# A change to a kernel

A Trainium2 kernel in raw Bass. Each change is traced through the code before it is run; then its result is given, and at the end why.

## The inputs

From the reference program:

~~~python
D_MODEL = 2048
BATCH = 1
SEQ = 256
DEPTH = 1
N_MIXERS = 2
HEAD_DIM = 128
GDN_QK_HEADS = D_MODEL // HEAD_DIM
GDN_V_HEADS = 2 * GDN_QK_HEADS
GDN_CONV = 4
GDN_CHUNK = 64
GDN_DQK = GDN_QK_HEADS * HEAD_DIM
GDN_DV = GDN_V_HEADS * HEAD_DIM
GDN_CONV_CH = 2 * GDN_DQK + GDN_DV
GDN_IN = GDN_CONV_CH + GDN_DV + 2 * GDN_V_HEADS
NSA_Q_HEADS = D_MODEL // HEAD_DIM
NSA_KV_HEADS = NSA_Q_HEADS // 4
NSA_GROUP = NSA_Q_HEADS // NSA_KV_HEADS
N_BRANCH = 3
CMP_LEN = 32
CMP_STRIDE = 16
SLC_LEN = 64
SLC_TOP = 16
WINDOW = 512
NSA_QBLOCK = 64
NSA_DQ = NSA_Q_HEADS * HEAD_DIM
NSA_DKV = NSA_KV_HEADS * HEAD_DIM
NSA_IN = NSA_DQ + 6 * NSA_DKV + NSA_Q_HEADS * N_BRANCH
_FF_RAW = -(-8 * D_MODEL // 3)
D_FF = -(-_FF_RAW // 256) * 256
ROPE_THETA = 10000.0
POS_OFFSET_MAX = 32768
LN_EPS = 1e-5
NORM_EPS = 1e-6
ALPHA_DN = (2 * DEPTH) ** 0.25
BETA_DN = (8 * DEPTH) ** -0.25
CHUNK = 64
CONV_WIDTH = D_MODEL
CONV_K = 3
SSM_WIDTH = D_MODEL // 2
SSM_GROUP = 16
SSM_STATE = 64
def setup_inputs(seed=0):
    out = dict(first_inputs(seed))
    for name, value in second_inputs(seed + 1).items():
        if name != "x":
            out[name + "_2"] = value
    return out
def setup_inputs(seed=0):
    import zlib
    import numpy as np
    out = dict(_drawn_inputs(seed))
    spreads = {}
    factors = {'mod_b': 4.884,
     'ln_b': 3.617,
     'gdn_norm_w': 3.353,
     'norm_g_2': 5.887,
     'a_re_2': 64.0,
     'a_im_2': 64.0,
     'log_dt_2': 64.0,
     'b_re_2': 64.0,
     'b_im_2': 64.0,
     'c_re_2': 64.0,
     'c_im_2': 64.0,
     'b_glu_2': 200.0,
     'final_g_2': 22.039,
     'd_skip_2': 4.817,
     'w_glu_2': 7.005,
     'w_out_b_2': 4.262}
    for name, (base, spread) in spreads.items():
        noise = np.random.default_rng([zlib.crc32(name.encode()), seed]).standard_normal(out[name].shape)
        drawn = base * np.exp(spread * noise) if base else spread * noise
        out[name] = __import__('jax').numpy.asarray(drawn.astype(out[name].dtype))
    for name, factor in factors.items():
        out[name] = (out[name] * factor).astype(out[name].dtype)
    return out
~~~

## The kernel

This version passes the check below. Parts that the changes do not touch are left out, as marked.

~~~python
import math
from contextlib import ExitStack
import concourse.bass as bass
import concourse.mybir as mybir
F32 = mybir.dt.float32
F32R = mybir.dt.float32r
ALU = mybir.AluOpType
ACT = mybir.ActivationFunctionType
P = 128
T = 256
TT = T // P
D = 2048
KD = D // P
NH = 32
NQK = 16
NIT = NQK // 2
VH = 4
GQ, GK, GV, GZ, GB, GA = 0, 2048, 4096, 8192, 12288, 12320
FF = 5632
KF = FF // P
PAIRS = 32
ALPHA = 2.0 ** 0.25
LN_EPS = 1e-5
EPS = 1e-6
LEVELS = (2, 4, 8, 16, 32)
BIG = -1.0e30
V_MODB, V_C, V_FG = 0, 96, 112
V_LNG, V_LNB, V_NG, V_CW2 = 128, 160, 192, 208
V_CW = 256
V_NW, V_BGLU, V_DSK = 512, 513, 521
V_ROWS = (128, 128, 128, 128, 17)
def order(*names):
    return {n: i + 1 for i, n in enumerate(names)}
# ... lines 34 to 40 stand in the diff
LN_QSCALE = -0.5 * math.log(128.0)
N_VEC = 12
NCH = 24
N_GDN = NCH * (NIT + 1)
RING = 3
PAUSE = (1, 4)
CK_FF = 40
CK_FB = CK_FF + 16
CK_FD = CK_FB + 24 * (KF // 4 - 1)
CK_HYB = CK_FD + 8
CK_MIX = CK_HYB + 32
CK_GA = CK_MIX + 128
CK_GLU = CK_GA + 8
CK_TAIL = CK_GLU + 8
CK_LAST = CK_TAIL + 3 * 28
CK_O = CK_LAST + 20
CK_END = CK_O + 32
AHEAD = 3
W_GDN = 128 * (NIT + 1)
def out_chunk(t):
    if t < 8:
        return t // 4, 12 + t % 4, t % 4 == 3
    return 2 + (t - 8) // 16, (t - 8) % 16, (t - 8) % 16 == 15
FIRST = [(g, 2 * c + i) for c in range(4) for g in range(3) for i in range(2)]
def chunk_of(g, n):
    return FIRST[n] if isinstance(g, int) and g == 0 else (n // 8, n % 8)
def gdn_bytes(g, n):
    return sum(32 if chunk_of(g, m)[0] == 0 else 16 for m in range(n % 4, n + 1, 4))
C_V, C_BG, C_CG, C_ZA, C_U, C_ZB, C_GA, C_GB = 0, 2048, 4096, 6144, 8192, 9216, 10240, 12288
MAGIC = 12582912.0
LN2_HI = 0.693359375
LN2_LO = math.log(2.0) - LN2_HI
TURN = (6.28125, 0.0019350051879882812, 2 * math.pi - 6.28125 - 0.0019350051879882812)
AO0 = 2
N_CST = 1 + 4 + 1 + 1 + 7
A0 = {"vec": 2, "cond": 3, "x3": 7, "beta": 8, "sp": 10, "tok": 13}
V0 = {"cw": 1, "gc": 2, "tok": 3}
MOD_SEQ = [c + 4 * i for c in range(4) for i in range(2)]
def build(nc, A, out):
    ctx = ExitStack()
    with ctx:
        def sb(name, shape, dt=F32):
            return ctx.enter_context(nc.sbuf_tensor(name, shape, dt))
        def sem(name):
            return ctx.enter_context(nc.semaphore(name))
        ident = sb("ident", [P, P])
        ones = sb("ones", [P, P])
        mneg = sb("mneg", [P, P])
        m1t = sb("m1t", [P, P])
        masks = sb("masks", [P, 6, P])
        msk = {s: masks[:, i, :] for i, s in enumerate(LEVELS + (64,))}
        vc = sb("vc", [P, 640])
        modt = sb("modt", [P, 96])
        cst = sb("cst", [P, 4])
        sc1p = sb("sc1p", [P, KD])
        condt = sb("condt", [P, KD])
        x_at = nc.sbuf_base
        xT = sb("xT", [P, KD, T])
        h_at = nc.sbuf_base
        sb("hT", [P, KD, T])
        wr_at = nc.sbuf_base
        wr = sb("wr", [P, 10, 1024])
        ARENA = 31900
        arena_at = nc.sbuf_base
        arena = sb("arena", [P, ARENA])
        at = [0]
        def take(*shape):
            n = 1
            for s in shape:
                n *= s
            v = arena[:, at[0]:at[0] + n]
            at[0] += n
            assert at[0] <= ARENA, at
            names = "abcd"[:len(shape)]
            return v.rearrange(f"p ({' '.join(names)}) -> p {' '.join(names)}",
                               **{k: s for k, s in zip(names[:-1], shape[:-1])}) if len(shape) > 1 else v
        oT = take(NH, T)
        xtok = oT[:, 0:16, :].rearrange("p a b -> p (a b)").rearrange("p (t n) -> p t n", t=TT)
        vstage = oT[:, 16:19, :].rearrange("p a b -> p (a b)")[:, 0:640].rearrange("p (t n) -> p t n", t=5)
        mw = [take(4, 512) for _ in range(2)]
        acc = take(2, 512)
        acc2 = mw[0][:, 0:2, :]
        mod_at = [at[0] + 2048 * i for i in range(3)]
# ... lines 124 to 129 left out
        tb_at = at[0]
# ... lines 131 to 134 left out
        db_at = at[0]
        dTb = take(8, P)
        lTb = take(8, P)
        mod_at.append(at[0])
        aTb = take(8, P)
        vtok = take(8, P)
        kg_at = at[0]
# ... lines 142 to 172 left out
        at[0] = 0
# ... lines 174 to 177 left out
        lnb_at = at[0]
# ... lines 179 to 181 left out
        assert at[0] == A1
        at[0] = B2
# ... lines 184 to 195 left out
        small_at = at[0]
# ... lines 197 to 203 left out
        at[0] = -(-at[0] // 8) * 8
        wx_at = at[0]
# ... lines 206 to 213 left out
        at[0] = 0
# ... lines 215 to 217 left out
        ya_at = at[0]
        yaT = take(KD, T)
        assert at[0] <= A1
        at[0] = B1
# ... lines 222 to 225 left out
        cg_at = at[0]
        cgb = take(4, T)
        cvb = take(4, T)
        m_at = at[0]
# ... lines 230 to 234 left out
        gb_at = at[0]
        ucur = [take(T) for _ in range(2)]
        assert at[0] <= small_at and gb_at + 4 * T <= small_at
# ... lines 238 to 244 left out
        at[0] = 0
        glu = take(8, T)
        gat = take(4, T)
        assert at[0] <= ya_at
        at[0] = gb_at
# ... lines 250 to 276 left out
        s_v = sem("s_v")
# ... lines 278 to 479 left out
        def _(pool):
# ... lines 481 to 510 left out
            def row_load(it):
                rows = gate_rows.rearrange("h (c t) -> c h t", c=TT)[:, bass.ds(it * VH, VH), :]
                for c in range(TT):
                    pool.dma_start(rowb[:, c], rows[c].unsqueeze(0).broadcast_to([P, VH, P])).then_inc(s_row, 16)
            def batch(it, o_low=None):
                if o_low:
                    o_low(1)
                for t in range(2):
                    mod_load(it * 8 + 32, t)
                for t in range(1, 22):
                    if o_low and t < 6:
                        o_low(t + 1)
                    low(it + 1, t + 2)
                    if t == 7 and not o_low:
                        pool.wait_ge(s_v, it * len(VO) + VO["dt"])
                        row_load(it + 1)
                    if t == 4:
                        mod_load(it * 8 + 32, 2)
                    if t >= 8 and t % 2 == 0 and t <= 16:
                        mod_load(it * 8 + 32, t // 2 - 1)
                if not o_low:
                    for t in range(RING):
                        low(it + 2, t)
# ... lines 534 to 540 left out
            pool.sem_inc(s_low, 4)
# ... lines 542 to 555 left out
            pool.wait_ge(s_v, NIT * len(VO))
# ... lines 557 to 602 left out
            pool.sem_inc(s_tab, 1)
# ... lines 604 to 617 left out
        def _(pe):
# ... lines 619 to 646 left out
            pe.sem_inc(s_pk, RING)
            pe.sem_inc(s_ck, 4)
# ... lines 649 to 718 left out
            def delta(it):
                bp, bv, ba = it * len(PEO), it * len(VO), it * len(AO)
                def V(name): pe.wait_ge(s_v, bv + VO[name])
                def Ac(name): pe.wait_ge(s_a, ba + AO0 + AO[name])
                pe.wait_ge(s_sq1, it + 1)
                pe.wait_ge(s_v, bv)
# ... lines 725 to 735 left out
                V("qkn")
# ... lines 737 to 749 left out
                V("u2")
# ... lines 751 to 761 left out
                V("at")
# ... lines 763 to 765 left out
                for s in LEVELS:
# ... lines 767 to 830 left out
                pe.wait_ge(s_acc, it * 8 + 40)
# ... lines 832 to 894 left out
            for t in range(CK_FF):
# ... lines 896 to 905 left out
                if t == 4:
                    pe.wait_ge(s_v, NIT * len(VO))
# ... lines 908 to 952 left out
            def down(j, per, c, it):
                pe.wait_ge(s_hg, it + 1)
                for n in range(4):
                    pe.wait_ge(s_dn, it * 4 + (n + 1))
# ... lines 957 to 992 left out
            pe.sem_inc(s_yp, 8)
# ... lines 994 to 1040 left out
        def _(act):
# ... lines 1042 to 1101 left out
            def delta(it):
                bp, bv = it * len(PEO), it * len(VO)
                def PEw(name): act.wait_ge(s_pe, bp + PEO[name])
                def V(name): act.wait_ge(s_v, bv + VO[name])
# ... lines 1106 to 1129 left out
                for s in LEVELS:
# ... lines 1131 to 1174 left out
            def beside(j, taps=True):
                steps = delta(j)
                for t in range(1, 24):
                    if t < 6 and not taps:
# ... lines 1179 to 1181 left out
                    elif taps:
# ... lines 1183 to 1186 left out
                    if t == 8 and taps:
                        tap(j + 1, 0)
                    if t == 16 and taps:
# ... lines 1190 to 1194 left out
            def turn(j, more=None):
# ... lines 1196 to 1200 left out
                act.wait_ge(s_v, j * len(VO) + VO["og"])
# ... lines 1202 to 1226 left out
            act.wait_ge(s_v, NIT * len(VO))
# ... lines 1228 to 1274 left out
            def gates(j, per, c, it):
                used(j, per, c)
                if not isinstance(it, int):
                    act.wait_ge(s_hm, it)
# ... lines 1279 to 1294 left out
            for sem in (s_uz, s_uz, s_za, s_gb):
                act.sem_inc(sem, 1)
# ... lines 1297 to 1359 left out
            act.sem_inc(s_sq, 1)
# ... lines 1361 to 1364 left out
        def _(dve):
# ... lines 1366 to 1398 left out
                m.then_inc(s_h1, 1)
                dve.wait_ge(s_h2, c + 1)
                x4, h4, l4 = (b[:, 4 * c:4 * c + 4, :].rearrange("p a b -> p (a b)") for b in (xT, h_s[0], h_s[1]))
                v.tensor_tensor(l4, x4, h4.bitcast(F32), ALU.subtract).then_inc(s_h3, 1)
            def mod_half(base, t, half):
                if half == 0:
                    dve.wait_ge(s_mw[t % 2], base * 8 + (16 * (t // 2 + 1) - 8 * 32))
                for k in range(2 * half, 2 * half + 2):
                    kk = (t % 4) * 4 + k
                    dst = acc[:, (t // 4) % 2, :]
                    if kk == 0:
                        m = v.tensor_scalar(dst, mw[t % 2][:, k, :], condt[:, kk:kk + 1], None, ALU.mult)
                    else:
                        m = stt(out=dst, in0=mw[t % 2][:, k, :], scalar=condt[:, kk:kk + 1], in1=dst,
                                op0=ALU.mult, op1=ALU.add)
                    if k < 3:
                        link(m)
                if half == 1:
                    m.then_inc(s_acc, 1)
                    dve.wait_ge(s_acc, base + t + 1)
            dve.wait_ge(s_a0, A0["cond"])
            def gate_weights():
                dve.wait_ge(s_wb1, 1)
                v.tensor_tensor(wb[1][:, 0:1024], wba, wb[0][:, 0:1024].bitcast(F32), ALU.subtract)
                v.tensor_tensor(wb[1][:, 1024:NWB], wba[:, 0:96], wb[0][:, 1024:NWB].bitcast(F32), ALU.subtract)\
                    .then_inc(s_wb2, 1)
            for i in range(8):
                if i >= 2:
                    dve.wait_ge(s_p0, 6 + i - 2)
                hook = None
                if i == 1:
                    hook = gate_weights
                elif i and i % 2 == 0:
                    hook = lambda i=i: hidden_first(i // 2 - 1)
                mod_first(i, hook)
            hidden_first(3)
            dve.wait_ge(s_vv, 96)
            restart()
            cwv = vc[:, V_CW:V_CW + 256].rearrange("p (a t) -> p a t", a=4)
            def taps(g):
                link(v.tensor_copy(cwc[:, :, 0:2], cwv[:, :, bass.ds(g * 2, 2)]))
                link(v.tensor_copy(cwc[:, :, 2:4], cwv[:, :, bass.ds(g * 2 + 16, 2)]))
                return v.tensor_copy(cwc[:, :, 4:8], cwv[:, :, bass.ds(g * 4 + 32, 4)])
            taps(0).then_inc(s_v0, 1)
            dve.wait_ge(s_a0, A0["sp"])
            gxv = lambda r: gx[0:NH, r, :]
            link(stt(out=gxv(1), in0=aT[0:NH], scalar=0.0, in1=bT[0:NH], op0=ALU.max, op1=ALU.add))
            link(v.tensor_scalar(gxv(1), gxv(1), alog[0:NH, 2:3], -1.0, ALU.mult, ALU.mult))
            link(v.memset(gxv(0), 1.0))
            for c in range(TT):
                link(v.tensor_tensor_scan(gx[0:NH, 3, c * P:(c + 1) * P], gx[0:NH, 0, c * P:(c + 1) * P],
                                          gx[0:NH, 1, c * P:(c + 1) * P], 0.0, ALU.mult, ALU.add))
            v.tensor_scalar(gx[0:NH, 0, 0:P], gx[0:NH, 3, 0:P], -1.0, gx[0:NH, 3, P - 1:P], ALU.mult, ALU.add)\
                .then_inc(s_v0, 1)
            dve.wait_ge(s_a0, A0["tok"])
            v.tensor_scalar(tk[:, 5, :], tk[:, 4, :], -1.0, None, ALU.mult).then_inc(s_v0, 1)
            def conv(g, grp):
                for sh in range(1, 4):
                    if sh == 1:
                        dve.wait_ge(s_cv, g * 8 + 4 * grp + 4)
                    for n in range(4):
                        tile = grp * 4 + n
                        m = stt(out=pend[:, tile, sh:T], in0=pg[grp][:, n * T:(n + 1) * T - sh],
                                scalar=cwc[:, 3 - sh, tile:tile + 1], in1=pend[:, tile, sh:T],
                                op0=ALU.mult, op1=ALU.add)
                    if sh < 3:
                        link(m)
                    else:
                        m.then_inc(s_cd, 1)
                    yield
            def bc_heads(m):
                return m[:].unsqueeze(1).broadcast_to([P, 8, P])
            def delta(it, mods):
                bp, ba, bv = it * len(PEO), it * len(AO), it * len(VO)
                def PEw(name): dve.wait_ge(s_pe, bp + PEO[name])
                def Ac(name): dve.wait_ge(s_a, ba + AO0 + AO[name])
                def done(m): m.then_inc(s_v, 1)
                restart()
                dve.wait_ge(s_v0, V0["tok"])
                dve.wait_ge(s_qk, it + 1)
# ... lines 1479 to 1488 stand in the diff
                        n = c * VH + h
                        m = stt(out=dTb[:, n, :], in0=rowb[:, c, h], scalar=tkc[:, c, h:h + 1], in1=mneg[:],
                                op0=ALU.subtract, op1=ALU.min)
# ... lines 1492 to 1497 stand in the diff
                for c in range(TT):
                    for h in range(VH):
                        n, b = c * VH + h, c * 2 + h // 2
                        m = stt(out=lTb[:, n, :], in0=pd[0][:, b * P:(b + 1) * P], scalar=tkc[:, 2 + c, h:h + 1],
                                in1=dTb[:, n, :], op0=ALU.mult, op1=ALU.mult)
                done(m)
                dve.wait_ge(s_v, bv + VO["lt"])
                link(v.tensor_tensor(Ub, lTb, bc_heads(m1t), ALU.mult))
                done(v.tensor_tensor(Ub, bc_heads(ident), Ub, ALU.subtract))
                for b in range(4):
                    m = v.tensor_tensor(aTb[:, 2 * b:2 * b + 2, :],
                                        pd[0][:, 512 + b * P:512 + (b + 1) * P].unsqueeze(1).broadcast_to([P, 2, P]),
                                        dTb[:, 2 * b:2 * b + 2, :], ALU.mult)
                done(m)
                yield
                par = 0
                Xf, Tf, Uf = (b.rearrange("p a b -> p (a b)") for b in (Xb, Tb, Ub))
                for s in LEVELS:
                    PEw(f"x{s}")
                    done(v.tensor_tensor(Xb, pd[par][:].rearrange("p (a b) -> p a b", b=P), bc_heads(msk[s]), ALU.mult))
                    par ^= 1
                    yield
                    PEw(f"tx{s}")
                    done(v.tensor_tensor(Tf, Tf, pd[par][:], ALU.subtract))
                    if s == 2:
                        pass
                    par ^= 1
                    par ^= 1
                    yield
                PEw("x64")
                done(v.tensor_tensor(Xb, pd[par][:].rearrange("p (a b) -> p a b", b=P), bc_heads(msk[64]), ALU.mult))
                yield
                PEw("ux64")
                done(v.tensor_tensor(Uf, Uf, pd[0][:], ALU.subtract))
                yield
                PEw("o0")
                done(v.tensor_copy(ob[:, 0:VH, :].rearrange("p a b -> p (a b)"), pd[0][:, 512:1024]))
                yield
                PEw("r")
                for h in range(VH):
                    m = stt(out=rhs1[:, h, :], in0=pd[1][:, h * P:(h + 1) * P], scalar=tkc[:, 5, h:h + 1],
                            in1=vtok[:, VH + h, :], op0=ALU.mult, op1=ALU.add)
                done(m)
                yield
                PEw("o1")
                done(v.tensor_tensor(ob[:, VH:8, :].rearrange("p a b -> p (a b)"),
                                     ob[:, VH:8, :].rearrange("p a b -> p (a b)"), pd[1][:, 0:512], ALU.add))
                Ac("rstd")
                done(v.tensor_tensor(ob, ob, rstd.unsqueeze(2).broadcast_to([P, 8, P]), ALU.mult))
                yield
            def columns(it):
                def PEw(name): dve.wait_ge(s_pe, it * len(PEO) + PEO[name])
                PEw("mod")
                v.tensor_tensor(modt[:, bass.ds(it * 8 + 32, 8)], pd[1][:, 0:8],
                                vc[:, bass.ds(it * 8 + V_MODB + 32, 8)], ALU.add).then_inc(s_v, 1)
            def finish(it):
                def PEw(name): dve.wait_ge(s_pe, it * len(PEO) + PEO[name])
                PEw("otr")
                dve.wait_ge(s_a, it * len(AO) + AO0)
                for c in range(TT):
                    m = stt(out=oT[:, bass.ds(it * VH, VH), c * P:(c + 1) * P],
                            in0=pd[0][:, c * 512:(c + 1) * 512].rearrange("p (h t) -> p h t", h=VH),
                            scalar=vc[:, V_NW:V_NW + 1], in1=zT[:, :, c * P:(c + 1) * P], op0=ALU.mult, op1=ALU.mult)
                m.then_inc(s_v, 1)
            for grp in range(2):
                for _ in conv(0, grp):
                    pass
            def mods(base, t):
                if t == 0:
                    mod_half(base, 0, 0)
                if t < 15:
                    mod_half(base, (t + 1) // 2, (t + 1) % 2)
            with dve.Fori(0, NIT - 1) as j:
                steps = delta(j, True)
                for t in range(17):
                    next(steps, None)
                    if t == 4:
                        first = conv(j + 1, 0)
                    if 4 <= t < 7:
                        next(first)
# ... lines 1578 to 1581 left out
                    mods(j * 8 + 32, t)
# ... lines 1583 to 1596 left out
            dve.sem_inc(s_lc, 4)
# ... lines 1598 to 1601 left out
            for t in range(17):
                next(steps, None)
                mods(NIT * 8 + 24, t)
# ... lines 1605 to 1697 left out
            def powers():
# ... lines 1699 to 1717 left out
                dve.sem_inc(s_vp, 1)
# ... lines 1719 to 1763 left out
            def hidden(j, per, c, it):
                restart()
                used(j, per, c)
                dve.wait_ge(s_sg, it + 1)
                v.tensor_tensor(fl(hgt), fl(sg), pg[1][:], ALU.mult).then_inc(s_hm, 1)
                dve.wait_ge(s_hm, it + 1)
# ... lines 1770 to 1777 left out
            dve.sem_inc(s_dn, 2)
# ... lines 1779 to 1835 left out
            dve.sem_inc(s_h, 2)
            dve.sem_inc(s_yt, 2)
            for sem in (s_bg, s_ya, s_m, s_ms):
                dve.sem_inc(sem, 1)
# ... lines 1840 to 1843 left out
            def taps(j):
                dve.wait_ge(s_tp, j + 1)
                for sh in (1, 2):
                    for n in range(4):
                        m = stt(out=cvb[:, n, sh:T], in0=cgb[:, n, 0:T - sh],
                                scalar=vc[:, bass.ds(j * 4 + (V_CW2 + (2 - sh) * KD + n), 1)], in1=cvb[:, n, sh:T],
                                op0=ALU.mult, op1=ALU.add)
                    link(m)
# ... lines 1852 to 1858 left out
            with dve.Fori(0, 4) as j:
                restart()
                stream(j, 32, CK_MIX, 32, {
                    **{4 * q + 1: (lambda q=q: pair(j, q)) for q in range(8)},
                    15: lambda: out_cg(j), 18: lambda: taps(j), 19: lambda: tile_out(j, 0), 24: lambda: out_bg(j),
# ... lines 1864 to 1932 left out
~~~

## The check

Each version is built for the chip and then run in the instruction-level simulator with its race detector on. The run must end, and the outputs must be finite and agree with the reference within bounds. A version can fail by a data race, a semaphore race, a deadlock, NaN or inf, wrong values, a read of memory that it has not written, or a refusal by the build. The simulator fills memory that was never written with NaN and refuses most reads of bytes that still belong to an earlier tile. The race detector takes semaphore waits and drains, with what follows from them, as order. Queue order serves between TensorE's matmuls and transposes, except in the row-tile case below; on another engine it does not order a compute instruction's write after an earlier compute instruction's read, whatever the distance. It also counts as data races, when nothing orders them, two engines on one PSUM bank and 32-partition quadrant, reads included; two matmuls from different row tiles of one tiling mode into one bank and quadrant; and two Pool instructions in which different Q7 cores both read or both write the same 16 partitions, the cores being counted from each operand's start partition. A wait on an engine's compute instruction covers its earlier compute instructions. Most reads of SBUF or PSUM bytes last written under another tensor's name are refused, padding included.

## Change 1, to the kernel above

~~~diff
--- before.py
+++ after.py
@@ -34,7 +34,7 @@
 PEO = order("ssq", "vtok", "gram", "ktok", "t2", "x2", "tx2", "u2", "x4", "tx4", "u4", "x8",
             "tx8", "u8", "x16", "tx16", "u16", "x32", "tx32", "u32", "x64", "ux64", "v0", "s", "o0", "r",
             "qs", "v1", "o1", "mod", "otr")
-VO = order("scal", "dt", "qkn", "lt", "u2", "at", *[f"{a}{s}" for s in LEVELS for a in ("x", "t")],
+VO = order("dt", "qkn", "scal", "lt", "u2", "at", *[f"{a}{s}" for s in LEVELS for a in ("x", "t")],
            "x64", "u64", "o0", "rhs1", "o1", "on", "modt", "og")
 AO = order("rn", "exp", "vtok", "kg", "t2", *[f"u{s}" for s in LEVELS], "v0", "s", "qs", "v1",
            "rstd", "qkv", "z")
@@ -1479,10 +1479,6 @@
                 fq = qk.rearrange("p a b -> p (a b)")
                 v.tensor_tensor(sqb, fq, fq, ALU.mult).then_inc(s_sq1, 1)
                 link(v.tensor_copy(tkc, tk[:, :, bass.ds(it * VH, VH)]))
-                if mods:
-                    done(taps(it + 1))
-                else:
-                    dve.sem_inc(s_v, 1)
                 dve.wait_ge(s_row, it * 32 + 32)
                 for c in range(TT):
                     for h in range(VH):
@@ -1492,6 +1488,11 @@
                 done(m)
                 Ac("rn")
                 done(v.tensor_tensor(qk.rearrange("p a b -> p (a b)"), qk.rearrange("p a b -> p (a b)"), rnb, ALU.mult))
+                if mods:
+                    done(taps(it + 1))
+                else:
+                    dve.wait_ge(s_v, bv + VO["qkn"])
+                    dve.sem_inc(s_v, 1)
                 yield
                 PEw("gram")
                 Ac("exp")
~~~

### Trace

1. Inventory.
   - Hunk 1 moves "scal" from first to third in `VO`. The values go from scal 1, dt 2, qkn 3 to dt 1, qkn 2, scal 3. "lt" stays 4, "u2" 5, "at" 6, and `len(VO)` is unchanged.
   - Hunk 2 removes `done(taps(it + 1))` / `dve.sem_inc(s_v, 1)` after the `tkc` copy.
   - Hunk 3 puts them after the `qk` normalisation, with a new `dve.wait_ge(s_v, bv + VO["qkn"])` in the else branch. Touched: `cwc`, `s_v`, and the link semaphore inside `taps`.

2. Do the names match the increments? In `delta(it, True)` the first `done(m)` follows the `dTb` loop and makes s_v bv+1, which is dt. The product on `qk` makes bv+2, qkn. The third copy of `taps` makes bv+3, scal. Then `lTb` makes bv+4, and `dve.wait_ge(s_v, bv + VO["lt"])` is met exactly. Trips 0, 3 and the last loop trip 6 differ only by `it * len(VO)`. Each trip still adds three here, so "og" and `NIT * len(VO)` stay correct.

3. Could the bare increment of the last group overtake? For it = 7 `mods` is false. `dve.sem_inc` is a sequencer operation, and the Trainium skill's PSUM page says such an increment does not wait for earlier engine work to complete. Without a wait it could lift s_v to bv+2 while the `qk` product was running, releasing the tensor engine early. The added wait for bv+2 requires both dt and qkn, whose instructions were issued before it. It can be met and forces order. Then the increment gives bv+3, and "lt" comes later. The concern is closed by that wait.

4. Can a loop trip's taps increment be mistaken for qkn? Its carrier is an engine instruction behind the product, and the first two copies of `taps` are linked with waits. The tensor engine's `V("qkn")` now asks bv+2, which dt plus the product reach. It no longer waits for scal, which it does not need for `qk`.

5. Does dt still protect what it guarded? Pool waits `it * len(VO) + VO["dt"]`, now bv+1, before `row_load(it + 1)` overwrites `rowb`. All eight reads of `rowb` precede the dt increment, which sits on the last of them, and a wait covers earlier instructions of that engine. The previous trip ends at bv, so bv+1 cannot be reached early. The `tkc` copy is linked before dt, so every dt waiter also has `tkc`.

6. Who reads the new `cwc`? On the vector engine, `conv(j + 1, 0)` first runs at t == 4, after `delta` has passed its wait for "lt" (bv+4); the copies are covered. `conv(j + 1, 1)` is later still.

7. The scalar engine's `tap(j + 1, 0)` stands at t == 8 in `beside`. Formerly dt implied the taps; now it does not. What orders the read? The tensor engine's `V("u2")` (bv+5) and `V("at")` (bv+6) both exceed bv+3. A scalar step fed by products after them follows the taps transitively. The bodies of the scalar `delta` and of `tap` are left out, so the precise link cannot be read. Eight steps in, with AO's order rn, exp, vtok, kg, t2, u2, the engine should be past a product that depends on "u2". This is the riskiest access.

8. Does the later write hurt earlier readers? Group `it` taps in `cwc` are read by the preceding trip's convolution and scalar taps. The overwrite moves behind `s_row`, the dt loop and `Ac("rn")`, so it only gains predecessors. On the vector engine itself the former waits `s_v0`, `s_qk` and `restart()` still stand ahead, and none is removed.

9. Is a cycle possible? The taps now come after `Ac("rn")`. A scalar or tensor wait for "scal" before rn or ssq would hang. The first printed waits of `delta` on the tensor engine are `s_sq1`, bv, then "qkn"; the product `sqb` still precedes everything. No printed wait names "scal". The scalar lines before rn are left out and prove nothing. "exp" needs dt, which does not depend on rn or the taps, and "lt" follows both.

10. Link count: between the `tkc` link and the two links in `taps` no other link is printed, so the sequence after `restart()` is the same. Operands, shapes and space are unchanged; `taps` on `cwc` is the same instruction as before.

11. Weighing: the renumbering agrees with issue order, and the sole sequencer increment is fenced. The riskiest access is the scalar read of `cwc` in `tap(j + 1, 0)`, which should be ordered through the tensor engine's `V("u2")`. The other reader is closed by `dve.wait_ge(s_v, bv + VO["lt"])`. The forecast is a pass, with a small remainder for a race or hang in the unprinted scalar lines.

Verdict before the run: it passes the check (chance of passing: 86 in 100).

### Result

The version passed the check. It also gave the right result on a Trainium2 chip.

## Why change 1 passed

A near version failed with a semaphore race:

~~~text
SemaphoreRace: DVE (I-18479) increments semaphore 130:s_v from 170 to 171 and is not ordered after Activation (I-16291)'s wait for it >= 169, which can be met by DVE (I-18476) (incremented it to 169) and also by this update: on hardware the wait may pass after either.
~~~

From that version to this one:

~~~diff
--- before.py
+++ after.py
@@ -1492,4 +1492,5 @@
                     done(taps(it + 1))
                 else:
+                    dve.wait_ge(s_v, bv + VO["qkn"])
                     dve.sem_inc(s_v, 1)
                 yield
~~~

The easiest place to break is the last group, where `mods` is false and `s_v` is raised by a bare `dve.sem_inc(s_v, 1)`. `VO` has 24 names and the last `it` is 7, so `bv` is 168: dt is 169, qkn 170, scal 171. The Trainium skill's PSUM page says a sequencer instruction waits only until earlier engine work is dispatched, not until it completes.

The added `dve.wait_ge(s_v, bv + VO["qkn"])` asks for 170, which needs both the dt and the qkn instructions complete. Only then does the bare increment give 171. The near version lacks this line. Its message says the step from 170 to 171 is not ordered after the Activation wait for >= 169, meant for I-18476. That bare increment could have supplied 169 before dt was complete. The message says the wait can be met by either increment; the bare one was ordered neither after that wait nor after the dt increment that the wait counts.

In the loop trips the third increment rides on the last copy of `taps`, a vector engine instruction. The three increments match the new order dt, qkn, scal, so "lt" at `bv + 4` is unchanged. The vector engine's own reads of `cwc` in `conv(j + 1, 0)` start at t == 4, behind its wait for "lt". The scalar engine's `tap(j + 1, 0)` at t == 8 is likely ordered through later waits whose lines are left out.

The trace in hindsight. Step 3 decided it: it found the unfenced bare increment and the wait that closes it. It described an early rise to `bv+2`, releasing the tensor engine. The near version's message names another waiter, Activation at 169 (`bv+1`), from the same missing order.

Step 7 ("should be past a product") and part of step 9 rested on left-out scalar lines. The pass settles, for the simulator, that `tap(j + 1, 0)` is ordered and that no scalar wait makes a cycle. The right result on the chip is one run and proves no order there.

To carry over. When an engine instruction's increment and its bare `sem_inc` substitute are moved behind other increments of the same semaphore, check that the bare one first waits for the value just before its own, or is otherwise ordered, for each wait that does not count it, after that wait or after the increments that the wait counts.
